# A change to a kernel

A Trainium2 kernel in raw Bass. Each change is traced through the code before it is run; then its result is given, and at the end why.

## The inputs

From the reference program:

~~~python
D_MODEL = 1024
BATCH = 1
SEQ = 1024
DEPTH = 2
DEC_BATCH = 8
DEC_SEQ = 16
PAST_LEN = 1024
CHUNK = 64
Q_BLOCK = 128
N_EVEN = (DEPTH + 1) // 2
N_ODD = DEPTH // 2
DN_ALPHA = (2.0 * DEPTH) ** 0.25
DN_BETA = (8.0 * DEPTH) ** -0.25
LN_EPS = 1e-5
NORM_EPS = 1e-6
ROPE_THETA = 500000.0
MLA_HEADS = 8
MLA_Q_LORA = 256
MLA_KV_LORA = 256
MLA_NOPE = 64
MLA_ROPE = 32
MLA_V = 64
MLA_SCALE = (MLA_NOPE + MLA_ROPE) ** -0.5
RET_HEADS = 8
RET_DK = 64
RET_DV = 64
RET_THETA = 10000.0
GLA_HEADS = 4
GLA_DK = 64
GLA_DV = 128
GLA_LOW_RANK = 16
GLA_GATE_NORM = 16.0
SWA_HEADS = 8
SWA_KV_HEADS = 2
SWA_GROUP = SWA_HEADS // SWA_KV_HEADS
SWA_HD = 64
WINDOW = 128
WINDOW_CHUNKS = WINDOW // CHUNK
SWA_ROT = SWA_HD // 4
SWA_SCALE = SWA_HD ** -0.5
D_FF = 2816
CONV_W = 3
EVEN_SIZES = (MLA_Q_LORA, MLA_KV_LORA, MLA_ROPE, RET_HEADS * RET_DK, RET_HEADS * RET_DK, RET_HEADS * RET_DV, RET_HEADS * RET_DV)
IN_EVEN = sum(EVEN_SIZES)
IN_ODD = sum(ODD_SIZES)
~~~

The reference program's inputs, by name, type and shape:

~~~text
x_prompt: float32 [1, 1024, 1024]
x_sample: float32 [8, 16, 1024]
cache_mla_ckv: float32 [1, 8, 1024, 256]
cache_mla_kpe: float32 [1, 8, 1024, 32]
state_ret: float32 [1, 8, 8, 64, 64]
state_gla: float32 [1, 8, 4, 64, 128]
cache_swa_k: float32 [1, 8, 128, 2, 64]
cache_swa_v: float32 [1, 8, 128, 2, 64]
state_ffn_conv: float32 [2, 8, 2, 5632]
w_in_even: float32 [1, 1024, 2592]
mla_q_norm: float32 [1, 256]
mla_w_uq: float32 [1, 256, 768]
mla_kv_norm: float32 [1, 256]
mla_w_ukv: float32 [1, 256, 1024]
ret_norm: float32 [1, 512]
w_out_even: float32 [1, 1024, 1024]
w_in_odd: float32 [1, 1024, 2320]
gla_w_a2: float32 [1, 16, 256]
gla_b_a: float32 [1, 256]
gla_norm: float32 [1, 512]
swa_sinks: float32 [1, 8]
w_out_odd: float32 [1, 1024, 1024]
ffn_w_up: float32 [2, 1024, 5632]
ffn_conv_w: float32 [2, 3, 5632]
ffn_conv_b: float32 [2, 5632]
ffn_w_down: float32 [2, 2816, 1024]
ln_mix_g: float32 [2, 1024]
ln_mix_b: float32 [2, 1024]
ln_ffn_g: float32 [2, 1024]
ln_ffn_b: float32 [2, 1024]
~~~

## The kernel

This version passes the check below. Parts that the changes do not touch are left out, as marked.

~~~python
from contextlib import contextmanager
import numpy as np
import concourse.bass as bass
from concourse import mybir
F = mybir.dt.float32
R = mybir.dt.float32r
ACT = mybir.ActivationFunctionType
ALU = mybir.AluOpType
AX = mybir.AxisListType
P = 128
D = 1024
KD = D // P
SEQ = 1024
TP = SEQ // P
NT = TP + 1
TOK = NT * P
NB = 8
# ... lines 18 to 27 left out
NJ = FF // P
# ... lines 29 to 89 left out
    def wait(self, pe, k, i=0):
# ... lines 91 to 103 left out
def phase_latents(c, M):
# ... lines 105 to 119 left out
    HALVES = (slice(0, 6), slice(6, NT))
# ... lines 121 to 288 left out
def phase_mla_prompt(c, M):
# ... lines 290 to 310 left out
    PLAN = [(-1, 0) + p for p in EARLY + tuple(("v", 0, t) for t in range(3))] + [(p[0], 0) + p[1:] for p in FIRST]
# ... lines 312 to 333 left out
    with nc.Block() as block:
# ... lines 335 to 365 left out
        def _(pe):
            def piece(j):
# ... lines 368 to 370 left out
                elif kind == "v":
# ... lines 372 to 377 left out
                for s in range(2):
                    if kind == "q":
                        last = nc.tensor.matmul(PS[:, bank(j), 0:GRP], wq[:, x, s, :], M.latT[:, s, g * GRP:(g + 1) * GRP], start=s == 0, stop=s == 1)
                    elif kind == "k":
                        last = nc.tensor.matmul(PS[:, bank(j), :], wk[:, s, :, :].rearrange("p x n -> p (x n)"), M.latT[:, 2 + s, g * 512:(g + 1) * 512],
                                                start=s == 0, stop=s == 1)
                    elif kind == "v":
# ... lines 385 to 441 left out
        def _(act):
            def piece(j):
# ... lines 444 to 447 left out
                elif kind == "k":
# ... lines 449 to 451 left out
                elif kind == "v":
# ... lines 453 to 533 left out
def phase_mla_sample(c, M, W):
# ... lines 535 to 579 left out
    with nc.Block() as block:
# ... lines 581 to 670 left out
        def _(act):
# ... lines 672 to 685 left out
            def step(b, s, now, last1, last2):
# ... lines 687 to 689 left out
                more = now and (not isinstance(b, int) or b + 1 < NB)
                if more:
# ... lines 692 to 714 left out
        def _(dve):
# ... lines 716 to 731 left out
            def step(b, s, now, last1, last2):
                more = now and (not isinstance(b, int) or b + 1 < NB)
                if more:
# ... lines 735 to 737 left out
                if now:
# ... lines 739 to 742 left out
                    if more:
# ... lines 744 to 787 left out
def phase_linear(c, block, ret, X, G):
# ... lines 789 to 818 left out
    S = c.sb(tag + "_state", [DK, 3, P])
# ... lines 820 to 826 left out
    names = ("consts", "chunk_used", "qk_ready", "vg_ready", "transposed", "qkT_ready", "scored", "pT_ready", "kv_done", "state_ready",
             "pv_done", "o_ready", "stats", "rstd", "turn_done", "vm_ready", "s0_loaded", "stored", "s1_ready", "dve", "act", "zeroed", "s0_used", "sc_ready", "s1_stored")
# ... lines 829 to 836 left out
    if True:
# ... lines 838 to 1039 left out
        def _(dve):
# ... lines 1041 to 1107 left out
            def centre(i, tiles):
                dve.wait_ge(orr, 9 * i + tiles[-1] + 1)
                if i + 1 < TURNS:
                    dve.wait_ge(pv, 9 * i + 9)
                    dve.sem_inc(s0u, 1)
                o = outputs_of(i, tiles).rearrange("p t (h d) -> p t h d", h=HH)
                if ret:
                    link(nc.vector.tensor_reduce(out=heads(tiles), in_=o, axis=AX.X, op=ALU.add))
                    link(nc.vector.tensor_scalar(heads(tiles), heads(tiles), -1.0 / dv, None, ALU.mult))
                    link(nc.vector.tensor_tensor(o, o, stats_of(tiles), ALU.add))
# ... lines 1118 to 1131 left out
            def norm_late(part):
                if part == 0:
                    centre(TURNS - 1, LATE)
# ... lines 1135 to 1143 left out
            for s in range(TILES + 2):
# ... lines 1145 to 1154 left out
                if s >= NT + 3:
                    i, p = (s - 3) // NT - 1, (s - 3) % NT
                    if p == 0:
                        centre(i, range(NT))
# ... lines 1159 to 1162 left out
                if s == TILES - 1:
                    centre(TURNS - 1, EARLY)
# ... lines 1165 to 1169 left out
def phase_swa(c, G):
# ... lines 1171 to 1200 left out
    ORDER = (TP,) + tuple(range(TP))
# ... lines 1202 to 1219 left out
    with nc.Block() as block:
# ... lines 1221 to 1279 left out
        def _(pe):
# ... lines 1281 to 1417 left out
            for s in range(SLOTS):
# ... lines 1419 to 1423 left out
                elif s < TILES:
# ... lines 1425 to 1656 left out
class Norm:
    def __init__(self, c, tag, gain, bias):
# ... lines 1659 to 1664 left out
        names = ("eps", "stats", "std", "rstd", "normed", "scaled", "x_ready")
# ... lines 1666 to 1668 left out
    def stats(self, dve, link, t):
        x, nc = self.c.XM[:, t, :], self.nc
        for q in range(2):
            last = nc.vector.bn_stats(self.sts[:, q, :], x[:, q * 512:(q + 1) * 512])
        link(last)
        link(nc.vector.bn_aggr(self.mv[:, t % 2, :], self.sts[:].rearrange("p a b -> p (a b)")))
        dve.sem_inc(self.var, 1)
# ... lines 1676 to 1684 left out
    def rstd(self, dve, link, t):
        nc, mv = self.nc, self.mv
        dve.wait_ge(self.std, t + 1)
        link(nc.vector.reciprocal(mv[:, t % 2, 1:2], mv[:, t % 2, 1:2]))
        link(nc.vector.tensor_scalar(self.nb[:, t % 2:t % 2 + 1], mv[:, t % 2, 0:1], mv[:, t % 2, 1:2], -1.0, ALU.mult, ALU.mult))
        dve.sem_inc(self.rs, 1)
    def centre(self, dve, link, t):
        x = self.c.XM[:, t, :]
        link(self.nc.vector.scalar_tensor_tensor(x, x, self.mv[:, t % 2, 0:1], self.gain, ALU.subtract, ALU.mult))
    def finish(self, dve, link, t, done):
        mv, x = self.mv[:, t % 2, 1:2], self.c.XM[:, t, :]
        dve.wait_ge(self.std, t + 1)
        link(self.nc.vector.reciprocal(mv, mv))
        self.nc.vector.scalar_tensor_tensor(x, x, mv, self.bias, ALU.mult, ALU.add).then_inc(done, 1)
    def normalise(self, act, t):
        act.wait_ge(self.rs, t + 1)
        x = self.c.XM[:, t, :]
        self.nc.scalar.activation(x, x, ACT.Identity, bias=self.nb[:, t % 2:t % 2 + 1], scale=self.mv[:, t % 2, 1:2]).then_inc(self.nd, 1)
    def scale(self, pool, t):
        pool.wait_ge(self.nd, t + 1)
        x = self.c.XM[:, t, :]
        self.nc.gpsimd.tensor_tensor(x, x, self.gain, ALU.mult).then_inc(self.gd, 1)
    def add_bias(self, eng, ops, t, done=None):
        eng.wait_ge(self.gd, t + 1)
        x = self.c.XM[:, t, :]
        ops.tensor_tensor(x, x, self.bias, ALU.add).then_inc(done or self.xr, 1)
def phase_trunk(c, block, layer, m, L):
    nc, A, PS = c.nc, c.A, c.PS
    tag = f"tk{layer}_"
    more = layer == 0
    AS_IS = 4 if layer == 0 else 0
    xTh, xTl, XM = c.xTh, c.xTl, c.XM
    if nc.sbuf_base < m.base + m.size:
        c.sb(tag + "fence", [P, (m.base + m.size - nc.sbuf_base + 3) // 4])
    xin = m.at(tag + "xin", 0, [P, 2, D])
    mgb = m.at(tag + "mix_gb", 8192, [P, 2, D])
    cv = m.at(tag + "c", 0, [P, 2, UW])
    gf = m.at(tag + "g", 9376, [P, TOK])
    whi = m.at(tag + "whi", 16384, [P, 2, KD, P], R)
    wlo = m.at(tag + "wlo", 24576, [P, 2, KD, P], R)
    u = m.at(tag + "u", 32768, [P, 2, UW])
    old = m.at(tag + "old", 42144, [P, 2, NJ * 16])
    new = m.at(tag + "new", 44960, [P, 2, NJ * 18])
    gh = m.at(tag + "gh", 48128, [P, 2, TOK], R)
    dhi = m.at(tag + "dhi", 57344, [P, 2, D], R)
    gl = m.at(tag + "gl", 65536, [P, 2, TOK], R)
    dlo = m.at(tag + "dlo", 74752, [P, 2, D], R)
    wraw = m.at(tag + "wraw", 83200, [P, 2, D])
    draw = m.at(tag + "draw", 91392, [P, D])
    cw = m.at(tag + "cw", 95488, [P, 2, NJ * 4])
    gz = [[m.at(f"{tag}g{part}_last{g}", at, [P, GRP], R) for g, at in enumerate(places)]
          for part, places in (("h", (83200, 84736, 20480)), ("l", (86272, 87808, 22016)))]
    dhz = m.at(tag + "dhi_last", 16384, [P, D], R)
    dlz = m.at(tag + "dlo_last", 24576, [P, D], R)
    fg = m.at(tag + "ffn_gain", 28672, [P, D])
    fb = m.at(tag + "ffn_bias", 32768, [P, D])
    mnorm = Norm(c, tag + "m_", mgb[:, 0, :], mgb[:, 1, :])
    fnorm = Norm(c, tag + "f_", fg[:], fb[:])
    resid = A["x_in"] if layer == 0 else A["x1"]
    dst = A["x1"] if layer == 0 else A["o_y"]
    flat = lambda a, b: PS[:, a:b, :].rearrange("p b n -> p (b n)")
    names = ("gb_loaded", "x_used", "mix_transposed", "mixT_hi", "mixT_ready", "last_half", "projected",
             "x_transposed", "xT_hi", "xT_ready", "resid_ready", "dve")
    (gl_, xu, mt, mh, ml, lh, om, xt, xh, xlo, xs, dch) = (c.sem(tag + s) for s in names)
    asis = c.sem(tag + "mix_as_is")
    xl = [c.sem(f"{tag}x_loaded{s}") for s in range(2)]
    mws = (m.mwp, m.mwv)
    names = ("consts", "a_loaded", "b_loaded", "d_loaded", "up_hi", "up_split", "d_hi", "d_split", "up_done", "u_ready", "c0_ready", "conv_done",
             "halo_ready", "state_kept", "silu_done", "g_ready", "g_hi", "g_split", "down_done", "added", "stored", "fdve", "conv_link",
             "fgb_loaded", "fx_transposed", "fxT_hi", "fxT_ready", "y_stored", "odd_normed")
    (cl, la, lb, ld, uh, us, dh, dsp, um, ur, c0, cvd, hl, sk, si, gr, ghd, gs, dm, ad, outs, fch, cch,
     fgl, fxt, fxh, fxlo, ys, fodd) = (c.sem(tag + s) for s in names)
    lab = (la, lb)
    LAST = NJ - 1
    ORDER0 = ((0, 0), (0, 1), (1, 0), (1, 1), (0, 2), (1, 2))
    HALVES = 2 * NT
    ADDED = HALVES * (NJ - 3)
    down_bank = lambda n: 3 + n % 5
    tail_pair = lambda t: t % 3
    f_banks = lambda t: 0 if t in (4, 6, 8) else 6
# ... lines 1765 to 1771 stand in the diff
    def ge(eng, sem, v):
        if not isinstance(v, int) or v > 0:
            eng.wait_ge(sem, v)
    def pick(ap, j):
        return ap[j] if isinstance(j, int) else one(ap, j)
    def cols(j, a, n):
        return slice(j * a, j * a + n) if isinstance(j, int) else bass.ds(j * a, n)
    def col4(j, n):
        return slice(4 * j + n, 4 * j + n + 1) if isinstance(j, int) else bass.ds(4 * j + n, 1)
    def pairs(eng, step):
        with eng.Fori(0, (NJ - 2) // 2) as r:
            step(2 * r + 1, 1)
            step(2 * r + 2, 0)
    def tile(t):
        return slice(t * P, (t + 1) * P)
    def by_k(ap):
        return ap.rearrange("p (k n) -> p k n", n=P)
    if True:
        @block.sync
        def _(sp):
            for k in range(4, KD):
                m.load(sp, k)
            sp.wait_ge(L.td, L.norms)
            sp.wait_ge(L.outs, 64 * (2 if layer == 0 else 1))
            sp.wait_ge(L.out1, 64 * (2 if layer == 0 else 1))
            for ab in range(2):
                sp.dma_start(wraw[:, ab, :], A["w_up"][layer, 0, ab]).then_inc(lab[ab], 16)
            sp.dma_start(draw[:], A["w_down"][layer, 0]).then_inc(ld, 16)
            sp.dma_start(cw[:], A["conv_w"][layer]).then_inc(cl, 16)
            for t in range(NT):
                if t < 2:
                    sp.wait_ge(mws[t], 3)
                else:
                    sp.wait_ge(xu, t - 1)
                sp.dma_start(xin[:, t % 2, :], resid[t]).then_inc(xl[t % 2], 16)
                if t == 1:
                    for half, n in enumerate(("ln_mix_g", "ln_mix_b")):
                        sp.wait_ge(mws[half], 4)
                        sp.dma_start(mgb[:, half, :], A[n][layer].partition_broadcast(P)).then_inc(gl_, 16)
            sp.wait_ge(om, NT)
            sp.dma_start(old[:], A["conv_old"][layer]).then_inc(cl, 16)
            def step(j, par):
                for ab in range(2):
                    sp.wait_ge(us, 2 * j + ab - 1)
                    sp.dma_start(wraw[:, ab, :], pick(A["w_up"][layer, :, ab], j)).then_inc(lab[ab], 16)
                sp.wait_ge(dsp, j)
                sp.dma_start(draw[:], pick(A["w_down"][layer], j)).then_inc(ld, 16)
            pairs(sp, step)
            step(LAST, 1)
            sp.wait_ge(um, 6 * NJ)
            sp.dma_start(fg[:], A["ln_ffn_g"][layer].partition_broadcast(P)).then_inc(fgl, 16)
            sp.wait_ge(cvd, CONVS)
            sp.wait_ge(sk, 2 * NJ)
            sp.dma_start(fb[:], A["ln_ffn_b"][layer].partition_broadcast(P)).then_inc(fgl, 16)
            sp.dma_start(A["o_conv"][layer], new[:]).then_inc(outs, 16)
            for t in range(NT):
                sp.wait_ge(*normed(t))
                sp.dma_start(dst[t], XM[:, t, :]).then_inc(ys, 16)
            sp.wait_ge(outs, 16)
            sp.wait_ge(ys, 16 * NT)
        @block.gpsimd
        def _(pool):
            for k in range(0, KD, 2):
                m.make_lo(pool, nc.gpsimd, k, m.mwp)
            for started in (ad, dm):
                pool.sem_inc(started, 1)
            def split_up(j, ab):
                pool.wait_ge(uh, 2 * j + ab + 1)
                nc.gpsimd.tensor_tensor(wlo[:, ab].rearrange("p k n -> p (k n)"), wraw[:, ab, :],
                                        whi[:, ab].rearrange("p k n -> p (k n)").bitcast(F), ALU.subtract).then_inc(us, 1)
            def halos(j):
                for ab in range(2):
                    ge(pool, cvd, 2 * j + ab - 1)
                    halo = u[:, ab, US:].rearrange("p (b t) -> p b t", b=NB)[:, :, 0:2]
                    nc.gpsimd.tensor_copy(halo, old[:, ab, cols(j, 16, 16)].rearrange("p (b t) -> p b t", b=NB)).then_inc(hl, 1)
            def split_down(j, par):
                pool.wait_ge(dh, j + 1)
                lo, hi = (dlz[:], dhz[:]) if par is None else (dlo[:, par, :], dhi[:, par, :])
                if par is None:
                    pool.wait_ge(um, 6 * LAST + 5)
# ... lines 1852 to 1896 left out
            for t in range(NT - len(WHOLE)):
                fnorm.scale(pool, t)
                if not by_dve(t):
                    fnorm.add_bias(pool, nc.gpsimd, t)
        @block.tensor
        def _(pe):
# ... lines 1903 to 1940 left out
            def down(j, par):
                pe.wait_ge(gs, j + 1)
                pe.wait_ge(dsp, j + 1)
                for n in range(HALVES):
                    ge(pe, ad, HALVES * j + max(n - 4, 0) + 1)
                    half_down(PS[:, down_bank(n), :], (gh[:, par], gl[:, par]), (dhi[:, par], dlo[:, par]), n // 2, n % 2, True, True).then_inc(dm, 1)
            def f_t(t):
                pe.wait_ge(*normed(t))
                if t == 4:
                    pe.wait_ge(ad, 1 + ADDED + 7)
                elif t:
# ... lines 1952 to 1959 left out
            def tail_two(t):
                pe.wait_ge(ad, 1 + ADDED + max(t - 2, 0))
# ... lines 1962 to 2029 left out
            for t in range(NT):
# ... lines 2031 to 2033 left out
                if more and t >= F_BEHIND:
                    f_t(t - F_BEHIND)
            if more:
                for t in range(NT - F_BEHIND, NT):
                    f_t(t)
        @block.scalar
        def _(act):
# ... lines 2041 to 2163 left out
            fnorm.early_root(act)
# ... lines 2165 to 2167 left out
            for t in range(NT):
                if more and t >= F_BEHIND:
                    f_hi(t - F_BEHIND)
                fnorm.root(act, t)
                if t not in WHOLE:
                    fnorm.normalise(act, t)
            if more:
                for t in range(NT - F_BEHIND, NT):
                    f_hi(t)
        @block.vector
        def _(dve):
            link = Chain(dve, dch)
            mnorm.set_eps(dve)
            fnorm.set_eps(dve)
            def mix_lo(t):
                if t:
                    dve.wait_ge(mh, t + 1)
                elif AS_IS:
# ... lines 2186 to 2199 left out
            m.make_lo(dve, nc.vector, 5, m.mwv)
            m.make_lo(dve, nc.vector, 7, m.mwv)
            for t in range(NT):
                if t + 1 < NT:
                    mix_lo(t + 1)
                if t >= 3:
                    x_lo(t - 3)
                if t >= 1:
                    mnorm.add_bias(dve, nc.vector, t - 1)
                dve.wait_ge(om, t + 1)
                dve.wait_ge(xl[t % 2], 16 * (t // 2 + 1))
                link(nc.vector.scalar_tensor_tensor(XM[:, t, :], xin[:, t % 2, :], ALPHA, flat(2 + 2 * (t % 2), 4 + 2 * (t % 2)), ALU.mult, ALU.add))
                dve.sem_inc(xu, 1)
                mnorm.stats(dve, link, t)
                mnorm.rstd(dve, link, t)
            x_lo(NT - 3)
            x_lo(NT - 2)
            mnorm.add_bias(dve, nc.vector, NT - 1)
            x_lo(NT - 1)
            def conv(j, ab):
                dve.wait_ge(c0, 2 * j + ab + 1)
                nc.vector.scalar_tensor_tensor(cv[:, ab, 2:], u[:, ab, 1:UW - 1], cw[:, ab, col4(j, 1)], cv[:, ab, 2:], ALU.mult, ALU.add).then_inc(cch, 1)
                dve.wait_ge(cch, 2 * j + ab + 1)
                nc.vector.scalar_tensor_tensor(cv[:, ab, 2:], u[:, ab, 0:UW - 2], cw[:, ab, col4(j, 0)], cv[:, ab, 2:], ALU.mult, ALU.add).then_inc(cvd, 1)
            def conv_group(g):
                a, _, n = GROUPS[g]
                for ab in range(2):
                    i = 2 * LAST + 2 * g + ab
                    out = cv[:, ab, 2 + a:2 + a + n]
                    dve.wait_ge(c0, i + 1)
                    nc.vector.scalar_tensor_tensor(out, u[:, ab, 1 + a:1 + a + n], cw[:, ab, col4(LAST, 1)], out, ALU.mult, ALU.add).then_inc(cch, 1)
                    dve.wait_ge(cch, i + 1)
                    nc.vector.scalar_tensor_tensor(out, u[:, ab, a:a + n], cw[:, ab, col4(LAST, 0)], out, ALU.mult, ALU.add).then_inc(cvd, 1)
            def gate_group(g):
                a, b, _ = GROUPS[g]
                dve.wait_ge(si, LAST + g + 1)
                dve.wait_ge(cvd, 2 * LAST + 2 * g + 2)
                if g == 0:
                    dve.wait_ge(gs, LAST)
                last = nc.vector.tensor_tensor(gf[:, a:b], cv[:, 0, 2 + a:2 + b], cv[:, 1, 2 + a:2 + b], ALU.mult)
                if g == 2:
                    new_a, new_b = (cv[:, ab, US:].rearrange("p (b t) -> p b t", b=NB)[:, :, 2:] for ab in range(2))
                    last = nc.vector.tensor_tensor(gf[:, SEQ:].rearrange("p (b t) -> p b t", b=NB), new_a, new_b, ALU.mult)
                last.then_inc(gr, 1)
            def gate(j):
                dve.wait_ge(si, j + 1)
                dve.wait_ge(cvd, 2 * j + 2)
                ge(dve, gs, j)
                nc.vector.tensor_tensor(gf[:, 0:SEQ], cv[:, 0, 2:US], cv[:, 1, 2:US], ALU.mult)
                new_a, new_b = (cv[:, ab, US:].rearrange("p (b t) -> p b t", b=NB)[:, :, 2:] for ab in range(2))
                nc.vector.tensor_tensor(gf[:, SEQ:].rearrange("p (b t) -> p b t", b=NB), new_a, new_b, ALU.mult).then_inc(gr, 1)
            def add(j, n):
                dve.wait_ge(dm, HALVES * j + n + 2)
                x = XM[:, n // 2, n % 2 * 512:n % 2 * 512 + 512]
                nc.vector.tensor_tensor(x, x, PS[:, down_bank(n), :], ALU.add).then_inc(ad, 1)
            def tail_add(t):
                dve.wait_ge(dm, 1 + ADDED + t + 1)
                b = 2 * tail_pair(t)
                nc.vector.tensor_tensor(XM[:, t, :], XM[:, t, :], flat(b, b + 2), ALU.add).then_inc(ad, 1)
            def step(j):
                conv(j, 0)
                for n in range(HALVES):
                    add(j - 1, n)
                conv(j, 1)
                gate(j)
            conv(0, 0)
            conv(0, 1)
            gate(0)
            dve.wait_ge(xs, NT)
            with dve.Fori(0, (NJ - 4) // 2) as r:
                step(2 * r + 1)
                step(2 * r + 2)
            step(LAST - 2)
            conv(LAST - 1, 0)
            conv(LAST - 1, 1)
            gate(LAST - 1)
            for g in range(3):
                conv_group(g)
                gate_group(g)
            def f_lo(t):
# ... lines 2280 to 2303 stand in the diff
def build(nc, A, mask_columns, stages=99):
    c = Ctx(nc, A)
    c.at = mask_columns
    c.xTh = c.sb("xT_hi", [P, KD, TOK], R)
    c.xTl = c.sb("xT_lo", [P, KD, TOK], R)
    c.XM = c.sb("x_or_mix", [P, NT, D])
    c.ident = c.sb("ident", [P, P])
    c.PS = nc.alloc_psum_tensor("psum", [P, 8, 512], F)
    c.masks = c.sb("masks", list(A["masks"].shape))
    def run(phase, *args):
        with nc.cleanup_on_exit():
            phase(c, *args)
    aligned = lambda: (nc.sbuf_base + 31) // 32 * 32
    W = Bag()
    W.w = Split(c, "retw", KD, 512, lambda i, k: A["w_ret"][i, k], base=aligned())
    W.prj, W.raw = c.sem("ret_projected"), 6
    with nc.cleanup_on_exit():
        M = Bag()
        M.latT = c.sb("latT", [P, 4, TOK])
        M.KT = c.sb("mla_kT", [P, TOK + 512])
        M.T = c.sb("mla_tab", [P, TOK])
        M.ckv_s = c.sb("ckv_new", [P, 256])
        M.wq = c.sb("mla_wq", [P, 2, 2, P])
        M.wk = c.sb("mla_wk", [P, 2, 2, NOPE])
        M.wl = c.sem("mla_w_loaded")
        M.kl = [c.sem(f"cacheT_loaded{b}") for b in range(2)]
        run(phase_latents, M)
        M.qabs = c.sb("q_abs", [P, 2, MLA_H, P])
        M.qpe = c.sb("q_pe", [P, MLA_H, P])
        M.wuv = c.sb("w_uv", [P, 2, 512])
        M.cache_end = c.sb("cacheT_end", [P, 512])
        if stages > 1:
            run(phase_mla_prompt, M)
        if stages > 2:
            run(phase_mla_sample, M, W)
    with nc.cleanup_on_exit():
        c.sb("ret_pad", [P, max(aligned() - nc.sbuf_base, 4) // 4])
        X = MixWeights(c, 0, aligned())
        with nc.Block() as block:
            phase_trunk(c, block, 0, X, phase_linear(c, block, True, X, W))
    with nc.cleanup_on_exit():
        G = Bag()
        G.dec = c.sb("gla_dec", [64, 96])
        G.decs = c.sb("gla_decs", [64, 32])
        c.sb("gla_pad", [P, max(aligned() - nc.sbuf_base, 4) // 4])
        base = aligned()
        G.eB = c.sb("gla_eB", [P, NT, 256])
        G.eN = c.sb("gla_eN", [P, NT, 256])
        G.w = Split(c, "glaw", KD, 384, lambda i, k: A["w_gla"][i, k], base=aligned())
        G.prj = c.sem("gla_projected")
        run(phase_swa, G)
        X = MixWeights(c, 1, base)
        with nc.Block() as block:
            phase_trunk(c, block, 1, X, phase_linear(c, block, False, X, G))
def rope_angles(pos, dim, theta):
    inv = (np.float32(1.0) / (np.float32(theta) ** (np.arange(0, dim, 2, dtype=np.float32) / np.float32(dim)))).astype(np.float32)
    ang = pos.astype(np.float32)[:, None] * inv[None, :]
    return np.cos(ang).astype(np.float32), np.sin(ang).astype(np.float32)
def constants():
    tok = np.arange(P)
    pos = np.concatenate([np.arange(SEQ), np.tile(PAST + np.arange(ST), NB)])
    stream = tok // ST
    out = {"ident": np.eye(P, dtype=np.float32)}
    m = {}
    tri = (tok[:, None] <= tok[None, :]).astype(np.float32)
    m["TRI"] = tri
    m["TRIS"] = tri * (stream[:, None] == stream[None, :])
    m["MID"] = tri - (tok[:, None] < 64).astype(np.float32)
    m["OWN8"] = (stream[:, None] == np.arange(NB)[None, :]).astype(np.float32)
    m["SEL"] = np.stack([tok < 64, tok >= 64, tok >= 0], 1).astype(np.float32)
    m["OWN"] = NEG * (stream[None, :] != np.arange(NB)[:, None]).reshape(1, NB * P)
    groups = {"masks": ("TRI", "TRIS", "MID", "OWN8", "SEL"), "mla_own": ("OWN",)}
    cols = {}
    for group, members in groups.items():
        rows = max(m[n].shape[0] for n in members)
        parts, at = [], 0
        for n in members:
            full = np.zeros((rows, m[n].shape[1]), np.float32)
            full[:m[n].shape[0]] = m[n]
            cols[n] = at
# ... lines 2384 to 2516 left out
~~~

## The check

Each version is built for the chip and then run in the instruction-level simulator with its race detector on. The run must end, and the outputs must be finite and agree with the reference within bounds. A version can fail by a data race, a semaphore race, a deadlock, NaN or inf, wrong values, a read of memory that it has not written, or a refusal by the build. The simulator fills memory that was never written with NaN and refuses most reads of bytes that still belong to an earlier tile. The race detector takes semaphore waits and drains, with what follows from them, as order. Queue order serves between TensorE's matmuls and transposes, except in the row-tile case below; on another engine it does not order a compute instruction's write after an earlier compute instruction's read, whatever the distance. It also counts as data races, when nothing orders them, two engines on one PSUM bank and 32-partition quadrant, reads included; two matmuls from different row tiles of one tiling mode into one bank and quadrant; and two Pool instructions in which different Q7 cores both read or both write the same 16 partitions, the cores being counted from each operand's start partition. A wait on an engine's compute instruction covers its earlier compute instructions. Most reads of SBUF or PSUM bytes last written under another tensor's name are refused, padding included.

## Change 1, to the kernel above

~~~diff
--- before.py
+++ after.py
@@ -1765,7 +1765,7 @@
     F_BEHIND = 4
     CONVS = 2 * NJ + 4
     GROUPS = ((0, GRP, GRP), (GRP, 2 * GRP, GRP), (2 * GRP, SEQ, UW - 2 - 2 * GRP))
-    WHOLE = (NT - 2, NT - 1)
+    WHOLE = (NT - 2, NT - 1) if more else tuple(range(NT))
     by_dve = lambda t: t in WHOLE or not more and t % 2 == 1
     def normed(t):
         return (fodd if by_dve(t) else fnorm.xr), len([x for x in range(t + 1) if by_dve(x) == by_dve(t)])
@@ -2280,24 +2280,40 @@
                 dve.wait_ge(fxh, t + 1)
                 nc.vector.tensor_tensor(xTl[:, :, tile(t)], by_k(flat(f_banks(t), f_banks(t) + 2)), xTh[:, :, tile(t)].bitcast(F), ALU.subtract).then_inc(fxlo, 1)
             flink = Chain(dve, fch)
-            for t in range(NT):
+            def add_and_stats(t):
                 tail_add(t)
                 dve.wait_ge(ad, 1 + ADDED + t + 1)
                 fnorm.stats(dve, flink, t)
+            for t in range(NT - 1):
+                add_and_stats(t)
                 if t >= 2 and by_dve(t - 2) and t - 2 not in WHOLE:
                     fnorm.add_bias(dve, nc.vector, t - 2, fodd)
+                if t - 1 in WHOLE:
+                    fnorm.finish(dve, flink, t - 1, fodd)
                 if t in WHOLE:
                     if t == WHOLE[0]:
                         dve.wait_ge(fgl, 32)
                     fnorm.centre(dve, flink, t)
-                if more and t >= F_BEHIND:
-                    f_lo(t - F_BEHIND)
-                if t in WHOLE:
-                    fnorm.finish(dve, flink, t, fodd)
                 else:
+                    if more and t >= F_BEHIND:
+                        f_lo(t - F_BEHIND)
                     fnorm.rstd(dve, flink, t)
+            tail_add(NT - 1)
             if more:
-                for t in range(NT - F_BEHIND, NT):
+                f_lo(NT - 2 - F_BEHIND)
+            dve.wait_ge(ad, 1 + ADDED + NT)
+            fnorm.stats(dve, flink, NT - 1)
+            if more:
+                f_lo(NT - 1 - F_BEHIND)
+            elif NT - 3 not in WHOLE and by_dve(NT - 3):
+                fnorm.add_bias(dve, nc.vector, NT - 3, fodd)
+            fnorm.finish(dve, flink, NT - 2, fodd)
+            fnorm.centre(dve, flink, NT - 1)
+            if more:
+                f_lo(NT - F_BEHIND)
+            fnorm.finish(dve, flink, NT - 1, fodd)
+            if more:
+                for t in range(NT - F_BEHIND + 1, NT):
                     f_lo(t)
 class Bag:
     pass
~~~

### Trace

1. The diff by hunk.
   - `WHOLE` stays `(7, 8)` in layer 0 (`more` true, NT = 9) and becomes `(0..8)` in layer 1. Through `by_dve` and `normed` this touches `fodd` and `fnorm.xr`, the Pool tail range `NT - len(WHOLE)`, and ACT's `normalise`.
   - The DVE tail gains `add_and_stats(t)`, run for t = 0..7.
   - `finish(t - 1)` now runs one iteration late, after `stats(t)`. `f_lo` is called only in the `else` arm.
   - Tile 8 is peeled: `tail_add(8)`, `f_lo(3)`, wait on `ad`, `stats(8)`, `f_lo(4)`, `finish(7)`, `centre(8)`, `f_lo(5)`, `finish(8)`, `f_lo(6..8)`. Buffers touched by the changed tail include XM, `mv` (two slots), `sts`, `nb`, `xTl`, and PSUM pairs 0/1, 4/5 and 6/7.

2. Coverage in layer 1. t=0: add, stats, `fgl` wait, `centre(0)`; -1 is not in WHOLE. t=1: stats(1), `finish(0)`, `centre(1)`. t=7: stats(7), `finish(6)`, `centre(7)`. Peel: tail_add(8), stats(8), the `elif` is false since 6 is in WHOLE, then `finish(7)`, `centre(8)`, `finish(8)`. Each tile is centred once, then finished once, and `fodd` reaches 9.

3. Coverage in layer 0. t=0..3 do `rstd`. t=4,5,6 do `f_lo(0)`, `f_lo(1)`, `f_lo(2)` and `rstd`. t=7 does `centre(7)` without `f_lo`. The peel gives f_lo 3, 4, 5 from `NT-2-4`, `NT-1-4`, `NT-4`, and `range(6, 9)` gives 6, 7, 8. All nine occur in order, so `fxlo` counts as before.

4. Consumers of `normed`. In layer 1 `normed(t)` is `(fodd, t+1)`; `finish` increments `fodd` in tile order on one engine, so SP's store of XM[t] follows its own write. In layer 0 tiles 0..6 give `(fnorm.xr, t+1)` and 7, 8 give fodd 1, 2, as before. Pool's range is 7 in layer 0 and 0 in layer 1. There ACT skips `normalise` for all tiles, so no printed wait on `nd`, `gd` or `rs` is stranded, and `f_t` runs only if `more`.

5. Does `stats(t)` overwrite an `mv` slot still read by ACT? In layer 0, `normalise(t-2)` reads `mv[t%2]` and nothing in `stats` waits for it. For t ≤ 7 the cover is `rstd(t-1)`, which waits `std >= t`. That is root(t-1), after normalise(t-2) on ACT, and a wait on an engine's compute instruction covers its earlier compute instructions. For t=7, `rstd(6)` waits std 7, covering normalise(5).

6. For stats(8) the old cover was `finish(7)` with std 8, now moved behind it. What protects normalise(6), which reads `mv[:, 0, 1:2]`? `f_lo(3)` comes before `stats(8)` and has `dve.wait_ge(fxh, t + 1)`, so fxh 4. ACT's loop runs root(6), normalise(6), then `f_hi(3)` at t=7. The body of `f_hi` is left out, but it stands in the ACT block and `fxh` is what `f_lo` waits for. That wait therefore covers normalise(6), and `bn_aggr` comes later.

7. The same slot in layer 1. ACT only runs `root`. stats(t) in iteration t follows `finish(t-2)` in iteration t-1, which waited `std >= t-1`, that is root(t-2). ACT's read and write of the slot are over. The only other `mv` reader is DVE.

8. DVE against itself. `finish(t-1)` ends in a `scalar_tensor_tensor` reading `mv[(t-1)%2]` with no link, and stats(t+1) writes that slot. Queue order does not order this. Between them stand the linked `centre(t)` and `wait_ge(ad, 1 + ADDED + t + 2)` on tail_add(t+1), a later DVE instruction. That wait covers the read. At the end, finish(7) has no later writer of slot 1.

9. Reads after writes on DVE. stats(t) reads XM[t] after the `ad` wait on tail_add(t); for tile 8 the wait is `1 + ADDED + 9`, still before `bn_stats`. `sts` is reused after a linked `bn_aggr`. `centre` writes XM[t] in place after linked reads and is itself linked before `finish` reads it. `centre(t)` uses mean column 0 while ACT's root works on the variance for `finish`. The bodies of `root` and `Chain` are left out; the previous version also called `centre` directly after `stats`, so the column sharing of that pair is unaltered.

10. Gain and bias. Layer 1 waits `fgl` 32 at t=0, before centre(0) and finish(0), so both 16-step DMAs have landed. SP needs `um` 6*NJ, `cvd` CONVS and `sk` 2*NJ. DVE's convolutions precede the tail: the last `conv_group(2)` gives 2*LAST+6 = 2*NJ+4 = CONVS. The incrementer of `sk` is left out; no printed line makes it wait on a tail addition. The regions at 28672 and 32768 are written under the same SP waits as before.

11. Deadlock in layer 0: tail_add(8) now precedes f_lo(3). It needs PE's tail(8), behind `f_t(3)`. `f_t(3)` uses banks 6/7, last read by f_lo(2), done at t=6; it also needs normed(3) from Pool. `tail_two(8)` needs only `ad` 1+ADDED+6. Neither needs f_lo(3).

12. Next, f_lo(3) needs f_hi(3), which ACT reaches after normalise(6), fed by rstd(6). f_lo(4) needs f_hi(4), from f_t(4) after tail(8) and `ad` +7, already met. finish(7) needs root(7), behind f_hi(3). finish(8) needs root(8), behind f_hi(4), with var 9 from stats(8). f_lo(5) needs f_hi(5), after root(8), and f_t(5), whose bank pair was freed by f_lo(3). f_t(7) and f_t(8) need fodd 1 and 2; both finishes precede f_lo(7). f_t(6) reuses pair 0 after f_lo(4). Lines 1952 to 1959 are left out, but a wait there for any earlier `fxlo` count up to t is served, as f_lo(0), f_lo(1) and f_lo(2) still come before tail_add(8), and f_t(4) and later come after tail(8). No cycle appears.

13. Deadlock in layer 1: PE tail(t) needs `ad` of max(t-2, 0) tail additions; DVE's added waits are `std`, fed by ACT root(t-1) from a var count already given. No cycle.

14. PSUM. tail_add(8) reads banks 4/5 (8%3 = 2) while PE may, after `ad` +7, write 0/1. f_lo(3) reads 6/7 after `fxh`, and f_t(4) writes 0/1. f_t(5) to 6/7 depends on f_lo(3) as before. Banks stay apart.

15. Values and legality. `(x-mean)*gain*rstd+bias` equals the former layer 1 result up to rounding. The operands are the same SBUF shapes already used for tiles 7 and 8.

16. Weighing. The riskiest access is `bn_aggr` of stats(8) over `mv[:, 0]` against ACT's normalise(6); `f_lo(NT - 2 - F_BEHIND)` placed before it closes it. What remains is unseen lines (`f_hi`, `root`, the `sk` producer). The forecast is a pass.

Verdict before the run: it passes the check (chance of passing: 88 in 100).

### Result

The version passed the check.

## Why change 1 passed

A near version failed with a data race:

~~~text
RaceCondition: Single-core race (core 0)
WRITE(tk1_f_mv) without proper synchronization with prior op READ(tk1_f_mv) which is Activation instruction #1934, but this WRITE is only synchronized with Activation instructions through #1933.
Prior Instruction I-19023 : ACT Activation wait:S[tk1_f_rstd]>=7 out=[dt.float32@x_or_mix_set+6144:[[9216, 128], [1, 1024]]] in=[dt.float32@x_or_mix_set+6144:[[9216, 128], [1, 1024]], dt.float32@tk1_f_negmean_set:[[2, 128], [1, 1]], dt.float32@tk1_f_mv_set+1:[[4, 128], [1, 1]], 0] func=ActivationFunctionType.Identity  update:S[tk1_f_normed]++1
[cut]
~~~

From that version to this one:

~~~diff
--- before.py
+++ after.py
@@ -1766,5 +1766,5 @@
     CONVS = 2 * NJ + 4
     GROUPS = ((0, GRP, GRP), (GRP, 2 * GRP, GRP), (2 * GRP, SEQ, UW - 2 - 2 * GRP))
-    WHOLE = (NT - 2, NT - 1)
+    WHOLE = (NT - 2, NT - 1) if more else tuple(range(NT))
     by_dve = lambda t: t in WHOLE or not more and t % 2 == 1
     def normed(t):
~~~

The tightest place is `fnorm.stats(dve, flink, NT - 1)`. Its `bn_aggr` rewrites `mv` slot 0, and it now runs before `finish` of tile 7, whose `std` wait used to stand in front of it.

The near version keeps `WHOLE = (NT - 2, NT - 1)` in layer 1. There ACT still runs `normalise(6)`, which waits `tk1_f_rstd` >= 7 and reads `tk1_f_mv_set+1`, slot 0. No `f_lo` runs in layer 1, and `finish(6)` is not called. The last `std` wait on DVE before `stats(8)` is the one in `rstd(6)`, met by `root(6)`, just before `normalise`. That fits the message: synchronised through #1933, while the read is #1934. The writer is not printed; it is likely that `bn_aggr`.

With `tuple(range(NT))` in layer 1, `if t not in WHOLE` removes every `normalise`. ACT then touches a slot only in `root`, and `finish(6)` at t = 7 waits `std` >= 7 before `stats(8)`.

Layer 0 still has `normalise(6)`. There `f_lo(NT - 2 - F_BEHIND)` comes first and waits `fxh` >= 4, which ACT's loop reaches after `normalise(6)`. The check's rule that a wait on an engine's compute instruction covers its earlier compute instructions decides layer 0; in layer 1 the wait is on `root(6)`, ACT's last access to the slot, itself.

On a chip. No chip run of this version is shown, and a pass in the simulator leaves that open.

The trace in hindsight. The forecast was right. Steps 6 and 7 decided it: step 6 closes tile 8's slot in layer 0, step 7 closes it in layer 1, where the near version raced. Step 6 rested on the left-out body of `f_hi`, assumed to raise `fxh`; step 9 on the left-out `root` and `Chain`; step 10 on the unseen producer of `sk`; step 12 on the left-out lines of `f_t`. The pass settles these for the simulator: no race on `mv`, no cycle. Step 16 names only the layer 0 pair as riskiest. The near run shows that the layer 1 pair depends on the `WHOLE` line, which step 7 had covered.

To carry over. When a peeled last iteration moves a statistics write ahead of the wait that used to precede it, check for each layer variant which remaining wait covers the other engine's last read of that two-slot buffer.
